# A change to a kernel

A Trainium2 kernel in Tile. Each change is traced through the code before it is run; then its result is given, and at the end why.

## The inputs

From the reference program:

~~~python
D_MODEL = 1024
BATCH = 1
SEQ = 1024
DEPTH = 1
DEC_BATCH = 8
DEC_SEQ = 8
PAST_LEN = 8192
PAGE_SIZE = 128
D_FF = 2816
POOL_WINDOWS = (2, 4, 8, 16)
N_POOL_GROUPS = 4
POOL_WIDTH = D_MODEL
POOL_GROUP = POOL_WIDTH // N_POOL_GROUPS
POOL_HIST = 16 - 1
SSD_EXPAND = 2
D_INNER = SSD_EXPAND * D_MODEL
SSD_HEAD_DIM = 64
N_SSD_HEADS = D_INNER // SSD_HEAD_DIM
N_SSD_GROUPS = 4
HEADS_PER_GROUP = N_SSD_HEADS // N_SSD_GROUPS
D_STATE = 128
CONV_WIDTH = 4
BC_DIM = N_SSD_GROUPS * D_STATE
CONV_DIM = D_INNER + 2 * BC_DIM
CHUNK = 128
N_BRANCHES = 2
IN_PROJ_DIM = POOL_WIDTH + D_INNER + CONV_DIM + N_SSD_HEADS + N_BRANCHES * D_MODEL
EPS = 1e-6
kernel_name = 'hybrid_pool_ssd_macaron_step'
~~~

The reference program's inputs, by name, type and shape:

~~~text
x_prompt: float32 [1, 1024, 1024]
x_sample: float32 [8, 8, 1024]
state_pool: float32 [1, 8, 15, 1024]
state_conv: float32 [1, 8, 3, 3072]
state_ssm: float32 [1, 8, 32, 64, 128]
norm_ffn1: float32 [1, 1024]
ffn1_w_in: float32 [1, 1024, 5632]
ffn1_w_out: float32 [1, 2816, 1024]
norm_mix: float32 [1, 1024]
w_in: float32 [1, 1024, 8224]
pool_w_group: float32 [1, 4, 256, 256]
pool_scale: float32 [1, 1024]
pool_w_out: float32 [1, 1024, 1024]
conv_w: float32 [1, 4, 3072]
conv_b: float32 [1, 3072]
dt_bias: float32 [1, 32]
a_log: float32 [1, 32]
d_skip: float32 [1, 32]
ssd_norm: float32 [1, 2048]
ssd_w_out: float32 [1, 2048, 1024]
w_o: float32 [1, 1024, 1024]
norm_ffn2: float32 [1, 1024]
ffn2_w_in: float32 [1, 1024, 5632]
ffn2_w_out: float32 [1, 2816, 1024]
norm_final: float32 [1024]
~~~

## The kernel

This version passes the check below. Parts that the changes do not touch are left out, as marked.

~~~python
from contextlib import ExitStack
import concourse.bass as bass
import concourse.tile as tile
from concourse import mybir
from concourse.masks import make_identity
from concourse._compat import with_exitstack
F32 = mybir.dt.float32
F32R = mybir.dt.float32r
AF = mybir.ActivationFunctionType
ALU = mybir.AluOpType
P = 128
D = 1024
KD = D // P
FF = 2816
NFF = FF // P
SEQ = 1024
NB, NT = 8, 8
NS = NB * NT
EPS = 1e-6
HIST = 15
CH = 128
NH, NG, HPG, HD, DS = 32, 4, 8, 64, 128
CONVD = 3072
OFF_U, OFF_Z, OFF_X, OFF_B, OFF_C = 0, 1024, 3072, 5120, 5632
OFF_DT, OFF_G0, OFF_G1 = 6144, 6176, 7200
HALVES = (0, 1)
NTOK = (512, 576)
PIECES = (((0, 512),), ((0, 288), (288, 576)))
FF_BLOCK = 4
N_ACT = 61
N_BIG = 3
N_W = 3
FFN_SHORT_FIRST = True
STEP = (6.5, 5.5)
STEP_S = 3.0
PACE = 2.5
@with_exitstack
def tile_hybrid_pool_ssd_macaron(
    ctx: ExitStack,
    tc: tile.TileContext,
    x_prompt, x_sample, state_pool, state_conv, state_ssm,
    norm_ffn1, ffn1_w_in, ffn1_w_out, norm_mix, w_in, pool_w_group, pool_scale, pool_w_out,
    conv_w, conv_b, dt_bias, a_log, d_skip, ssd_norm, ssd_w_out, w_o,
    norm_ffn2, ffn2_w_in, ffn2_w_out, norm_final,
    c_tri, c_strict, c_tri_s, c_strict_s, c_bsel, c_invcnt,
    y_prompt, y_sample, new_pool_p, new_conv_p, new_ssm_p, new_pool_s, new_conv_s, new_ssm_s,
):
    nc = tc.nc
    V, S, T, G = nc.vector, nc.scalar, nc.tensor, nc.gpsimd
    dma = nc.sync.dma_start
    cp = ctx.enter_context(tc.tile_pool(name="const", bufs=1))
    sp = ctx.enter_context(tc.tile_pool(name="work", bufs=2))
    pp = ctx.enter_context(tc.tile_pool(name="psum", bufs=8, space=bass.MemoryType.PSUM))
    dp = ctx.enter_context(tc.tile_pool(name="dram", bufs=1, space=bass.MemoryType.DRAM))
    uid = [0]
    def nm(s):
        uid[0] += 1
        return f"{s}_{uid[0]}"
    def act(shape=(P, 576), dt=F32, name="a"):
        return sp.tile(list(shape), dt, tag="act", bufs=N_ACT, name=nm(name))
    def big(dt=F32, name="b"):
        return sp.tile([P, 4, 576], dt, tag="big", bufs=N_BIG, name=nm(name))
    def small(shape, name="s", bufs=2, dt=F32):
        return sp.tile(list(shape), dt, tag=name, bufs=bufs, name=nm(name))
    def psum(tag="ps", name="ps"):
        return pp.tile([P, 512], F32, tag=tag, bufs=4, name=nm(name))
    pe = [0.0]
    chains = []
    class Chain:
        def __init__(self, gen, delay):
            self.gen, self.due, self.done = gen, pe[0] + delay, False
        def step(self):
            try:
                self.due = pe[0] + (next(self.gen) or 0.0)
            except StopIteration:
                self.done = True
                chains.remove(self)
    def start(gen, delay=0.0):
        c = Chain(gen, delay)
        chains.append(c)
        return c
    def later(delay, fn):
        def g():
            fn()
            return
            yield
        return start(g(), delay)
    def finish(c):
        while not c.done:
            c.step()
    def tick():
        while chains:
            c = min(chains, key=lambda q: q.due)
            if c.due > pe[0]:
                return
            c.step()
    def mm(out, lhsT, rhs, start=True, stop=True):
        T.matmul(out, lhsT, rhs, start=start, stop=stop)
        pe[0] += max(out.free_size(), 64) / 2400.0 * (1 if rhs.dtype == F32R else 4)
    def tr(out, in_, idn):
        T.transpose(out, in_, idn)
        pe[0] += 0.107
    def const(shape, src, name):
        t = cp.tile(list(shape), F32, tag=name, name=name)
        nc.scalar.dma_start(t, src)
        return t
    ident = cp.tile([P, P], F32, tag="ident", name="ident")
    make_identity(nc, ident)
    ones = cp.tile([P, P], F32, tag="ones", name="ones")
    G.memset(ones, 1.0)
    rows = []
    def row_vec(src1d, n):
        rows.append((src1d, n))
        return sum(r[1] for r in rows[:-1])
    i_g1 = row_vec(norm_ffn1[0], KD)
    i_gm = row_vec(norm_mix[0], KD)
    i_g2 = row_vec(norm_ffn2[0], KD)
    i_ps = row_vec(pool_scale[0], KD)
    i_sn = row_vec(ssd_norm[0], 16)
    i_cb = row_vec(conv_b[0], 24)
    i_cw = [row_vec(conv_w[0, j], 24) for j in range(2)]
    nr1 = sum(r[1] for r in rows)
    i_cw += [row_vec(conv_w[0, j], 24) for j in range(2, 4)]
    nr = sum(r[1] for r in rows)
    cols = cp.tile([P, nr], F32, tag="cols", name="cols")
    for lo_, hi_ in ((0, nr1), (nr1, nr)):
        rt = act((P, P), name="rows")
        at = 0
        for src, n in rows:
            if lo_ <= at < hi_:
                nc.scalar.dma_start(rt[at - lo_ : at - lo_ + n, :], src.rearrange("(k p) -> k p", p=P))
            at += n
        pt = psum("ps", "prow")
        T.transpose(pt[:, : hi_ - lo_], rt[: hi_ - lo_, :], ident[: hi_ - lo_, : hi_ - lo_])
        V.tensor_copy(cols[:, lo_:hi_], pt[:, : hi_ - lo_])
    cwh = cp.tile([P, 5, 24], F32, tag="cwh", name="cwh")
    for j in range(4):
        V.tensor_scalar_mul(cwh[:, j, :], cols[:, i_cw[j] : i_cw[j] + 24], 0.5)
    V.tensor_scalar_mul(cwh[:, 4, :], cols[:, i_cb : i_cb + 24], 0.5)
    tri = const((P, P), c_tri, "tri")
    strict = const((P, P), c_strict, "strict")
    tri_s = const((NS, NS), c_tri_s, "tri_s")
    strict_s = const((NS, NS), c_strict_s, "strict_s")
    bsel = const((NS, NB), c_bsel, "bsel")
    invcnt = const((P, 16), c_invcnt.partition_broadcast(P), "invcnt")
    dtb = const((NH, 1), dt_bias[0].rearrange("(h o) -> h o", o=1), "dtb")
    Abc = const((P, NH), a_log[0].partition_broadcast(P), "Abc")
    Dcol = cp.tile([P, 16], F32, tag="Dcol", name="Dcol")
    dsk = d_skip[0].rearrange("(q h) -> h q", h=2)
    for hh in range(2):
        nc.scalar.dma_start(Dcol[hh * HD : (hh + 1) * HD, :], dsk[hh].partition_broadcast(HD))
    S.activation(Abc, Abc, AF.Exp)
    V.tensor_scalar_mul(Abc, Abc, -1.0)
    xdtp = []
    for i in range(2):
        t = cp.tile([P, 4, 2, P], F32, tag=f"xdtp{i}", name=f"xdtp{i}")
        G.memset(t, 0.0)
        xdtp.append(t)
    xdt_n = [0]
    xspill = [[dp.tile([P, NTOK[h]], F32, tag=f"xs{h}_{m}", name=f"xspill{h}_{m}") for m in range(KD)] for h in HALVES]
    accd = [[dp.tile([P, NTOK[h]], F32, tag=f"ac{h}_{m}", name=f"accd{h}_{m}") for m in range(KD)] for h in HALVES]
    acs_d = [dp.tile([4, NH, CH], F32, tag=f"acsd{h}", name=f"acsd{h}") for h in HALVES]
    acs_sd = dp.tile([NH, NS], F32, tag="acssd", name="acssd")
    cd_sd = dp.tile([NH, NB], F32, tag="cdsd", name="cdsd")
    def load_w(w, k0, nk, c0, ncol=P):
        raw, wh, wl = (sp.tile([P, 4 * P], d, tag=t, bufs=N_W, name=nm(t))[:, : nk * ncol]
                       for t, d in (("wraw", F32), ("wh", F32R), ("wl", F32R)))
        dma(raw.rearrange("p (k c) -> p k c", c=ncol),
            w[k0 * P : (k0 + nk) * P, c0 : c0 + ncol].rearrange("(k p) c -> p k c", p=P))
        S.activation(wh, raw, AF.Copy)
        V.tensor_tensor(wl, raw, wh.bitcast(F32), op=ALU.subtract)
        return wh.rearrange("p (k c) -> p k c", c=ncol), wl.rearrange("p (k c) -> p k c", c=ncol)
    def products(out, Wh, Wl, kk, cs, xs, k, nk):
        for ps_, (W, lo_) in enumerate(((Wh, False), (Wh, True), (Wl, False))):
            for (h, fh, fl), pts in zip(xs, out):
                X = (fl if lo_ else fh)[k]
                for pt, (a, b) in zip(pts, PIECES[h]):
                    mm(pt[:, : b - a], W[:, kk, cs], X[:, a:b],
                       start=(k == 0 and ps_ == 0), stop=(k == nk - 1 and ps_ == 2))
    def banks(xs, tag, name):
        return [[psum(tag, name) for _ in PIECES[x[0]]] for x in xs]
    def dense(w, rk0, nk, c0, xs, tag="pd", name="pd"):
        out = banks(xs, tag, name)
        for kb in range(0, nk, 4):
            n4 = min(4, nk - kb)
            wh, wl = load_w(w, rk0 + kb, n4, c0)
            for kk in range(n4):
                products(out, wh, wl, kk, slice(0, P), xs, kb + kk, nk)
                tick()
        return out
    def dense2(w, rk0, c0, xs, tags=("pd", "pd"), name="pd"):
        wh, wl = load_w(w, rk0, 2, c0, 2 * P)
        for j in range(2):
            out = banks(xs, tags[j], name)
            for k in range(2):
                products(out, wh, wl, k, slice(j * P, (j + 1) * P), xs, k, 2)
            yield out
            tick()
    def split(src, hi, lo, scale=1.0):
        S.activation(hi, src, AF.Identity, scale=scale)
        if isinstance(scale, float) and scale == 1.0:
            V.tensor_tensor(lo, src, hi.bitcast(F32), op=ALU.subtract)
        else:
            V.scalar_tensor_tensor(lo, src, scale, hi.bitcast(F32), op0=ALU.mult, op1=ALU.subtract)
    def newton(ss, fr):
        r, t = fr
        S.activation(r, ss, AF.Sqrt)
        V.reciprocal(r, r)
        V.tensor_tensor(t, r, r, op=ALU.mult)
        V.tensor_tensor(t, t, ss, op=ALU.mult)
        V.tensor_scalar(t, t, -0.5, 1.5, op0=ALU.mult, op1=ALU.add)
        V.tensor_tensor(r, r, t, op=ALU.mult)
    def rstd(tiles, h, count, out, pace=1.0):
        N = NTOK[h]
        nch = 4 + h
        s = act((P, N), name="ssq")
        for i, x in enumerate(tiles):
            if i == 0:
                S.activation(s, x, AF.Square)
            else:
                q = act((P, N), name="sq")
                S.activation(q, x, AF.Square)
                V.tensor_tensor(s, s, q, op=ALU.add)
            if i % 2:
                yield pace
        yield max(pace, 1.5)
        pt = psum("ps", "pss")
        for c in range(nch):
            n = P if c < 4 else NS
            mm(pt[:n, c : c + 1], s[:, c * P : c * P + n], ones[:, 0:1])
        sm = small((P, 3, 5), "rsm", 2)
        v = sm[:, 2, :nch]
        if h == 1:
            G.memset(sm[:, 2, 4:5], 1.0)
        V.tensor_scalar(sm[:, 2, :4], pt[:, :4], 1.0 / count, EPS, op0=ALU.mult, op1=ALU.add)
        if h == 1:
            V.tensor_scalar(sm[:NS, 2, 4:5], pt[:NS, 4:5], 1.0 / count, EPS, op0=ALU.mult, op1=ALU.add)
        newton(v, (sm[:, 0, :nch], sm[:, 1, :nch]))
        rb = act((P, 4, P), name="rb")
        rbs = small((NS, P), "rbs", 1) if h == 1 else None
        rbc = [rb[:, c, :] for c in range(4)] + [rbs]
        for c in range(nch):
            n = P if c < 4 else NS
            V.tensor_scalar_mul(rbc[c], ones[:n, :], sm[:n, 0, c : c + 1])
        yield 4.0
        r = act((P, N), name="r")
        for a, b in ((0, 4), (4, 5))[: 1 + h]:
            pt = psum("ps", "prb")
            for c in range(a, b):
                n = P if c < 4 else NS
                mm(pt[:, (c - a) * P : (c - a) * P + n], rbc[c], ident[:n, :n])
            S.copy(r[:, a * P : min(b * P, N)], pt[:, : min(b * P, N) - a * P])
        out.append(r)
        yield 1.5
    def norm_split(xt, h, gi, out, pace=1.0):
        N = NTOK[h]
        rr = []
        yield from rstd(xt, h, D, rr, pace)
        hi, lo = [], []
        for k in range(KD):
            a = act((P, N), F32R, "hi")
            b = act((P, N), F32R, "lo")
            t = act((P, N), name="xn")
            V.tensor_tensor(t, xt[k], rr[0], op=ALU.mult)
            split(t, a, b, cols[:, gi + k : gi + k + 1])
            hi.append(a)
            lo.append(b)
            yield pace
        out.append((h, hi, lo))
    def copied(out, pts, h):
        for pt, (a, b) in zip(pts, PIECES[h]):
            S.copy(out[:, a:b], pt[:, : b - a])
    def func(out, pts, h, f, scale=1.0):
        for pt, (a, b) in zip(pts, PIECES[h]):
            S.activation(out[:, a:b], pt[:, : b - a], f, scale=scale)
    def h_tiles(nb):
        room = []
        for _ in range(N_BIG):
            t = big(F32R, "hb")
            room += [t[:, j, :] for j in range(4)]
        while len(room) < 4 * nb:
            room.append(act((P, 576), F32R, "hs"))
        out = []
        for h in HALVES:
            t = [[room.pop(0)[:, : NTOK[h]] for _ in range(nb)] for _ in range(2)]
            out.append((h, t[0], t[1]))
        return out
    def ffn(xt, xs, wi, wo, before, after, first_out=lambda: None):
        blocks = [(b0, min(FF_BLOCK, NFF - b0)) for b0 in range(0, NFF, FF_BLOCK)]
        if FFN_SHORT_FIRST:
            blocks = [(0, NFF % FF_BLOCK)] + [(b, FF_BLOCK) for b in range(NFF % FF_BLOCK, NFF - FF_BLOCK, FF_BLOCK)]
            blocks += [(NFF - FF_BLOCK, FF_BLOCK // 2), (NFF - FF_BLOCK // 2, FF_BLOCK // 2)]
        for i, (b0, nb) in enumerate(blocks):
            hp = h_tiles(nb)
            for grp in ((0,), (1,)) if i == 0 else (HALVES,):
                if i == 0:
                    before(grp[0])
                gx = [xs[h] for h in grp]
                for j in range(nb):
                    ff = b0 + j
                    pg = dense(wi, 0, KD, ff * P, gx, "pd", "pg")
                    sg = []
                    for h, pts in zip(grp, pg):
                        g_ = act((P, NTOK[h]), name="g")
                        func(g_, pts, h, AF.Silu)
                        sg.append(g_)
                    pu = dense(wi, 0, KD, FF + ff * P, gx, "ps", "pu")
                    for h, pts, g_ in zip(grp, pu, sg):
                        for pt, (a, b) in zip(pts, PIECES[h]):
                            V.tensor_tensor(g_[:, a:b], g_[:, a:b], pt[:, : b - a], op=ALU.mult)
                        split(g_, hp[h][1][j], hp[h][2][j])
            last = i == len(blocks) - 1
            if i == 0:
                first_out()
            for grp in ((0,), (1,)) if last else (HALVES,):
                for m in range(KD):
                    po = dense(wo, b0, nb, m * P, [hp[h] for h in grp], ("pd", "ps")[m % 2], "po")
                    for h, pts in zip(grp, po):
                        x_ = xt[h][m]
                        for pt, (a, b) in zip(pts, PIECES[h]):
                            V.scalar_tensor_tensor(x_[:, a:b], pt[:, : b - a], 0.5, x_[:, a:b],
                                                   op0=ALU.mult, op1=ALU.add)
                if last:
                    after(grp[0])
    xt = [None, None]
    xs = [None, None]
    def tok_rstd(src, n):
        ss = small((P, 4), "fss", 3)
        for q in range(2):
            junk = act((P, 512), name="junk")
            S.activation(junk[:n], src[q][:n], AF.Square, accum_out=ss[:n, q : q + 1])
        V.tensor_tensor(ss[:n, 2:3], ss[:n, 0:1], ss[:n, 1:2], op=ALU.add)
        V.tensor_scalar(ss[:n, 2:3], ss[:n, 2:3], 1.0 / D, EPS, op0=ALU.mult, op1=ALU.add)
        fr = small((P, 2), "fr", 3)
        newton(ss[:n, 2:3], (fr[:n, 0:1], fr[:n, 1:2]))
        return fr[:n, 0:1]
    def feature_major(h, src, k, put):
        q, c = k // 4, (k % 4) * P
        pt = psum("ps", "ptx")
        for i in range(4):
            tr(pt[:, i * P : (i + 1) * P], src[i][q][:, c : c + P], ident)
        put(pt, 0, 512)
        if h == 1:
            pt = psum("ps", "ptx")
            tr(pt[:, :NS], src[4][q][:NS, c : c + P], ident[:NS, :NS])
            put(pt[:, :NS], 512, 576)
    def load_x(h, raws):
        N = NTOK[h]
        blocks = [(x_prompt[0, (4 * h + i) * P : (4 * h + i + 1) * P, :], P) for i in range(4)]
        if h == 1:
            blocks.append((x_sample.rearrange("b t d -> (b t) d"), NS))
        for src, n in blocks:
            t = [act((P, 512), name="xin") for _ in range(2)]
            for q in range(2):
                dma(t[q][:n, :], src[:, q * 512 : (q + 1) * 512])
            raws.append(t)
        yield 0.2
        xn = []
        for (src, n), t in zip(blocks, raws):
            r = tok_rstd(t, n)
            xn.append([act((P, 512), name="xnt") for _ in range(2)])
            for q in range(2):
                V.tensor_scalar_mul(xn[-1][q][:n], t[q][:n], r)
            yield 0.5
        hi, lo = [], []
        for k in range(KD):
            a_, b_ = act((P, N), F32R, "hi"), act((P, N), F32R, "lo")
            def put(pt, a, b):
                split(pt[:, : b - a], a_[:, a:b], b_[:, a:b], cols[:, i_g1 + k : i_g1 + k + 1])
            feature_major(h, xn, k, put)
            hi.append(a_)
            lo.append(b_)
            yield 0.5
        xs[h] = (h, hi, lo)
    def load_res(h, raws):
        xt[h] = []
        for k in range(KD):
            x_ = act((P, NTOK[h]), name="x")
            def put(pt, a, b):
                (V.tensor_copy if k % 2 else S.copy)(x_[:, a:b], pt[:, : b - a])
            feature_major(h, raws, k, put)
            xt[h].append(x_)
            yield 1.0
    ch, raws, hn = {}, ([], []), []
    def before1(h):
        if h == 0:
            finish(start(load_x(0, raws[0])))
            ch["b"] = start(load_x(1, raws[1]), 1.0)
            ch["ra"] = start(load_res(0, raws[0]), 8.0)
        else:
            finish(ch["b"])
            finish(ch["ra"])
            ch["rb"] = start(load_res(1, raws[1]), 3.0)
    def after1(h):
        if h == 0:
            ch["hn"] = start(norm_split(xt[0], 0, i_gm, hn))
        for m in range(KD):
            dma(xspill[h][m], xt[h][m])
    def first_out():
        finish(ch["rb"])
    ffn(xt, xs, ffn1_w_in[0], ffn1_w_out[0], before1, after1, first_out)
    finish(ch["hn"])
    W = w_in[0]
    uhist = cp.tile([P, KD, HIST], F32, tag="uhist", name="uhist")
    chist = cp.tile([P, 24, 3], F32, tag="chist", name="chist")
    hstate = [None] * NG
    wg = pool_w_group[0]
    def reload(h):
        t = []
        for m in range(KD):
            x_ = act((P, NTOK[h]), name="xr")
            dma(x_, xspill[h][m])
            t.append(x_)
        return t
    def evac_raw(pts, h, raw, off, raws, offs):
        if h == 0:
            S.copy(raw[:, off : off + 512], pts[0][:, :512])
            return
        S.copy(raw[:, off : off + 288], pts[0][:, :288])
        S.copy(raw[:, off + 288 : off + 512], pts[1][:, :224])
        S.copy(raws[:, :, offs : offs + NT], pts[1][:, 224:288].rearrange("p (b t) -> p b t", t=NT))
    def mix_dt(h, xs, out):
        N = NTOK[h]
        nch = 4 + h
        n = nch * NH
        pd = dense(W, 0, KD, OFF_DT, xs, name="pdt")[0]
        dfm = act((NH, N), name="dfm")
        for pt, (a, b) in zip(pd, PIECES[h]):
            S.activation(dfm[:, a:b], pt[:NH, : b - a], AF.Identity, bias=dtb)
        def chain():
# ... lines 431 to 443 left out
            dt = small((P, 160), "dt", 2)[:, :n]
            xx = x_[:, :n]
            S.activation(e, xx, AF.Abs)
            S.activation(e, e, AF.Exp, scale=-1.0)
            V.tensor_scalar_add(s, e, 2.0)
            V.reciprocal(s, s)
# ... lines 450 to 456 left out
            V.scalar_tensor_tensor(dt, e, 2.0, q, op0=ALU.mult, op1=ALU.add)
            V.tensor_tensor(dA.rearrange("p (c h) -> p c h", h=NH), dt.rearrange("p (c h) -> p c h", h=NH),
                            Abc.unsqueeze(1).broadcast_to([P, nch, NH]), op=ALU.mult)
            yield 12
            acs = small((P, 160), "acs", 2)[:, :n]
            dtd = small((P, 160), "dtd", 2)[:, :n]
            cd = small((P, 128), "cd", 2)
            pa = psum("ps", "pacs")
            mm(pa[:, 0:128], tri, dA[:, :128])
            mm(pa[:, 128:256], strict, dA[:, :128])
            mm(pa[:, 256:384], ones, dA[:, :128])
            mm(pa[:, 384:512], dA[:, :128], tri)
            afm = act((P, P), name="afm")
            V.tensor_copy(acs[:, :128], pa[:, 0:128])
            S.activation(dtd[:, :128], pa[:, 128:256], AF.Exp)
            S.activation(cd, pa[:, 256:384], AF.Exp)
            V.tensor_copy(afm, pa[:, 384:512])
            dma(acs_d[h].rearrange("c h l -> (c h) l"), afm)
            V.tensor_tensor(dtd[:, :128], dtd[:, :128], dt[:, :128], op=ALU.mult)
            cdp = None
            if h == 1:
                ps_ = psum("ps", "pacss")
                ds_ = dA[:NS, 128:160]
                mm(ps_[:NS, 0:32], tri_s, ds_)
                mm(ps_[:NS, 32:64], strict_s, ds_)
                mm(ps_[:NH, 64:128], ds_, tri_s)
                mm(ps_[:NH, 128:136], ds_, bsel)
                V.tensor_copy(acs[:NS, 128:160], ps_[:NS, 0:32])
                S.activation(dtd[:NS, 128:160], ps_[:NS, 32:64], AF.Exp)
                V.tensor_tensor(dtd[:NS, 128:160], dtd[:NS, 128:160], dt[:NS, 128:160], op=ALU.mult)
                sfm = act((NH, 128), name="sfm")
                V.tensor_copy(sfm[:, 0:64], ps_[:NH, 64:128])
                S.activation(sfm[:, 64:72], ps_[:NH, 128:136], AF.Exp)
                dma(acs_sd, sfm[:, 0:64])
                dma(cd_sd, sfm[:, 64:72])
                cdp = small((P, 16, NB), "cdp", 1)
                csrc = cd_sd.rearrange("(q h) b -> h q b", h=2)
                for hh in range(2):
                    dma(cdp[hh * HD : (hh + 1) * HD], csrc[hh].partition_broadcast(HD))
            out.extend([dt, acs, dtd, cd, cdp])
        return start(chain())
    def mix_pool(h, xs, sin):
        N = NTOK[h]
        if h == 1:
            ost = [act((79, 512), name="ost") for _ in range(2)]
        fh, fl = [None] * KD, [None] * KD
        dh, dl = [None] * KD, [None] * KD
        def u_tile(k):
            w = 2 << (k // 2)
            raws = None
            if h == 1:
                raws = act((P, NB, HIST + NT), name="urs")
                pt = psum("ps", "puh")
                tr(pt[:, :120], sin[k // 4][:, (k % 4) * P : (k % 4 + 1) * P], ident[:120, :120])
                S.copy(raws[:, :, :HIST], pt[:, :120].rearrange("p (b r) -> p b r", r=HIST))
# ... lines 512 to 520 left out
            else:
                st = small((P, 79), "ust", 2)
                V.tensor_copy(st[:, :HIST], raw[:, 512 : 512 + HIST])
                V.tensor_copy(st[:, HIST:].rearrange("p (b t) -> p b t", t=NT), raws[:, :, HIST:])
                def put():
                    pt = psum("ps", "pust")
                    tr(pt[:79, :P], st, ident)
                    S.copy(ost[k // 4][:, (k % 4) * P : (k % 4 + 1) * P], pt[:79, :P])
                later(4, put)
            dh[k], dl[k] = act((P, N), F32R, "dh"), act((P, N), F32R, "dl")
            dd = act((P, N), name="dd")
            cur, curs = raw, raws
            sh = 1
            while sh < w:
# ... lines 535 to 537 left out
                if h == 1:
                    nxs = act((P, NB, HIST + NT), name="uss")
                    V.tensor_tensor(nxs[:, :, 2 * sh - 1 :], curs[:, :, 2 * sh - 1 :],
                                    curs[:, :, sh - 1 : HIST + NT - sh], op=ALU.add)
                    curs = nxs
                cur = nx
                sh *= 2
            V.scalar_tensor_tensor(dd[:, :512], cur[:, HIST:], 1.0 / w, raw[:, HIST:], op0=ALU.mult, op1=ALU.subtract)
            if h == 0:
                V.tensor_tensor(dd[:, : w - 1], cur[:, HIST : HIST + w - 1], invcnt[:, : w - 1], op=ALU.mult)
                V.tensor_tensor(dd[:, : w - 1], dd[:, : w - 1], raw[:, HIST : HIST + w - 1], op=ALU.subtract)
            else:
                V.scalar_tensor_tensor(dd[:, 512:].rearrange("p (b t) -> p b t", t=NT), curs[:, :, HIST:], 1.0 / w,
                                       raws[:, :, HIST:], op0=ALU.mult, op1=ALU.subtract)
            split(dd, dh[k], dl[k])
        def group(gi):
            sl = slice(gi * 2, gi * 2 + 2)
            for j, pg in enumerate(dense2(wg[gi], 0, 0, [(h, dh[sl], dl[sl])], name="pgm")):
                m = gi * 2 + j
                fh[m], fl[m] = act((P, N), F32R, "fh"), act((P, N), F32R, "fl")
                for pt, (a, b) in zip(pg[0], PIECES[h]):
                    split(pt[:, : b - a], fh[m][:, a:b], fl[m][:, a:b], cols[:, i_ps + m : i_ps + m + 1])
        t0 = [None] * KD
        def gate(m):
            pg = dense(W, 0, KD, OFF_G0 + m * P, xs, name="pg0")[0]
            t0[m] = act((P, N), name="t0")
            func(t0[m], pg, h, AF.Tanh, 0.5)
        for gi in range(4):
            u_tile(2 * gi)
            u_tile(2 * gi + 1)
            if gi:
                group(gi - 1)
        gate(0)
        gate(1)
        group(3)
        gate(2)
        if h == 1:
            def put():
                for q in range(2):
                    cs = slice(q * 512, (q + 1) * 512)
                    dma(new_pool_p[0, 0, :, cs], ost[q][:HIST, :])
                    for b in range(NB):
                        dma(new_pool_s[0, b, 7:HIST, cs], ost[q][HIST + b * NT : HIST + (b + 1) * NT, :])
                dma(new_pool_s[0, :, 0:7, :], state_pool[0, :, 8:HIST, :])
# ... lines 582 to 589 left out
    def conv_tile(h, xs, ct, out, hs, st, si):
        N = NTOK[h]
        pc = dense(W, 0, KD, OFF_X + ct * P, xs, name="pc")[0]
        raw = act((P, 3 + 512), name="craw")
        raws = small((P, NB, 3 + NT), "crs", 2) if h == 1 else None
# ... lines 595 to 615 left out
        V.scalar_tensor_tensor(out, th, 1.0, t, op0=ALU.add, op1=ALU.mult)
    def proj_group(h, xs, g):
        N = NTOK[h]
# ... lines 619 to 629 left out
            def hist():
                pt = psum("ps", "pch")
                for i in range(6):
                    s_ = cin2[:, i * P : (i + 1) * P] if i < 2 else cin[:, (i - 2) * P : (i - 1) * P]
                    tr(pt[:, i * 24 : (i + 1) * 24], s_, ident[:24, :24])
                V.tensor_copy(hist6.rearrange("p i r -> p (i r)"), pt[:, :144])
# ... lines 636 to 641 left out
        if h == 1:
            def put():
                o1, o2 = act((27, 512), name="co1"), act((27, 256), name="co2")
                p1, p2 = psum("ps", "pco1"), psum("ps", "pco2")
                for i in range(2):
                    tr(p2[:27, i * P : (i + 1) * P], st[:, i, :], ident)
                for i in range(4):
                    tr(p1[:27, i * P : (i + 1) * P], st[:, 2 + i, :], ident)
                S.copy(o1, p1[:27, :512])
                S.copy(o2, p2[:27, :256])
                cs_ = new_conv_s[0].rearrange("b r c -> (b r) c")
                for dst, rs in ((new_conv_p[0, 0], slice(0, 3)), (cs_, slice(3, 27))):
                    dma(dst[:, g * 512 : (g + 1) * 512], o1[rs, :])
                    dma(dst[:, 2048 + g * P : 2048 + (g + 1) * P], o2[rs, 0:128])
                    dma(dst[:, 2560 + g * P : 2560 + (g + 1) * P], o2[rs, 128:256])
            later(6, put)
        return Bf, Cf, xs4
    def ssd_a(h, g, c, Bf, Cf, xs4, dts):
        dt, acs, dtd, cd, cdp = dts
        smp = c == 4
        L = NS if smp else CH
        t0 = 512 if smp else c * CH
        tok = slice(t0, t0 + L)
        hc = c * NH + g * HPG
        hcs = slice(hc, hc + HPG)
        nq = 1 if smp else 2
        hq = HPG // nq
# ... lines 669 to 679 left out
        for j in range(4):
            tr(px[:L, j * P : (j + 1) * P], xs4[:, j, tok], ident)
        pb = psum("ps", "pcb")
        mm(pb[:L, 0:L], Bf[:, tok], Cf[:, tok])
        tr(pb[:L, 128:256], Bf[:, tok], ident)
        cbm = small((P, P), "cbm", 2)
        V.tensor_tensor(cbm[:L, :L], pb[:L, :L], tri_s if smp else tri, op=ALU.mult)
        btok = small((P, P), "btok", 2)
        S.copy(btok[:L, :], pb[:L, 128:256])
        xp = xdtp[xdt_n[0] % 2]
        xdt_n[0] += 1
        xpo = xp.rearrange("p q h c -> p q (h c)")
        xpo = bass.AP(tensor=xpo.tensor, offset=xpo.offset, ap=[xpo.ap[0], [256, 4], [192, 2], [1, HD]])[:L]
        pxv = px[:L, :].rearrange("p (q h d) -> p q h d", h=2, d=HD)
        dtv = dt[:L, hcs].rearrange("p (q h) -> p q h", h=2).unsqueeze(3).broadcast_to([L, 4, 2, HD])
        V.tensor_tensor(xpo, pxv, dtv, op=ALU.mult)
        xd = act((P, 512), name="xd")
        V.tensor_tensor(xd[:L, :].rearrange("p (h d) -> p h d", d=HD), px[:L, :].rearrange("p (h d) -> p h d", d=HD),
                        dtd[:L, hcs].unsqueeze(2).broadcast_to([L, HPG, HD]), op=ALU.mult)
        ea = act((P, 4, L), name="ea")
        for q, ab in enumerate(abs_):
            av = ab.rearrange("p (q h) l -> p q h l", h=2)
            ev = ea[:, q * (hq // 2) : (q + 1) * (hq // 2), :]
            for hh in range(2):
                S.activation(ev[hh * HD : (hh + 1) * HD], av[hh * HD : (hh + 1) * HD, :, hh, :], AF.Exp)
            for i in range(hq):
                V.tensor_scalar(ab[:L, i, :], ab[:L, i, :], acs[:L, hc + q * hq + i : hc + q * hq + i + 1], 0.0,
                                op0=ALU.subtract, op1=ALU.min)
            S.activation(ab[:L], ab[:L], AF.Exp)
            V.tensor_tensor(ab[:L], ab[:L], cbm[:L, :L].unsqueeze(1).broadcast_to([L, hq, L]), op=ALU.mult)
        return abs_, xp, xd, ea, btok, L, tok
    def ssd_b(h, g, c, a, Cf, y4, dts):
        dt, acs, dtd, cd, cdp = dts
        abs_, xp, xd, ea, btok, L, tok = a
        smp = c == 4
        hc = c * NH + g * HPG
        hcs = slice(hc, hc + HPG)
        ysl = y4[:, :, tok]
        first = h == 0 and c == 0
        hold = hstate[g]
        if smp:
            bblk = [act((NS, 4, P), name="bblk") for _ in range(2)]
            for i in range(2):
                V.tensor_tensor(bblk[i], btok[:NS, :].unsqueeze(1).broadcast_to([NS, 4, P]),
                                bsel[:, i * 4 : i * 4 + 4].unsqueeze(2).broadcast_to([NS, 4, P]), op=ALU.mult)
            po = psum("ps", "pyos")
            units = [(pr, bh) for pr in range(4) for bh in range(2)]
            def src(u):
                gp = g * 4 + u[0]
                return state_ssm[0, u[1] * 4 : u[1] * 4 + 4, 2 * gp : 2 * gp + 2].rearrange("b h p n -> (h p) b n")
            def load(u):
                t = act((P, 4, P), name="h0")
                dma(t, src(u))
                return t
            def turn(h0):
                pt = psum("ps", "ph0T")
                for b in range(4):
                    tr(pt[:, b * P : (b + 1) * P], h0[:, b, :], ident)
                hT = act((P, 4, P), name="h0T")
                S.copy(hT.rearrange("p b n -> p (b n)"), pt)
                return hT
# ... lines 741 to 766 left out
        py = psum("ps", "pyd")
# ... lines 768 to 789 left out
    def ssd_group(h, g, Bf, Cf, xs4, y4, dts):
        N = NTOK[h]
# ... lines 792 to 820 left out
    def gating(h, g, y4, z4, out):
        N = NTOK[h]
# ... lines 823 to 838 left out
    def mix_half(h, hn, prep_next):
        N = NTOK[h]
        xs = [hn]
        acc2 = [None] * KD
        t1 = [None] * KD
        def z_tiles(g):
            z4 = []
            for j in range(4):
                pz = dense(W, 0, KD, OFF_Z + (g * 4 + j) * P, xs, name="pz")[0]
                z = act((P, N), name="z")
                func(z, pz, h, AF.Tanh, 0.5)
                for pt, (a, b) in zip(pz, PIECES[h]):
                    V.scalar_tensor_tensor(z[:, a:b], z[:, a:b], 1.0, pt[:, : b - a], op0=ALU.add, op1=ALU.mult)
                z4.append(z)
            return z4
        def ssd_out(g, yn):
            for m in range(KD):
                pb = dense(ssd_w_out[0], g * 4, 4, m * P, [yn], name="pso")[0]
                if g == 0:
                    acc2[m] = act((P, N), name="acc2")
                for pt, (a, b) in zip(pb, PIECES[h]):
                    if g == 0:
                        S.copy(acc2[m][:, a:b], pt[:, : b - a])
                    else:
                        V.tensor_tensor(acc2[m][:, a:b], acc2[m][:, a:b], pt[:, : b - a], op=ALU.add)
        def gate1(m):
            pg = dense(W, 0, KD, OFF_G1 + m * P, xs, name="pg1")[0]
            t1[m] = act((P, N), name="t1")
            func(t1[m], pg, h, AF.Tanh, 0.5)
# ... lines 868 to 894 left out
        def merge_head():
            for m in range(KD):
                ac = act((P, N), name="ac")
                dma(ac, accd[h][m])
                V.scalar_tensor_tensor(acc2[m], t1[m], 1.0, acc2[m], op0=ALU.add, op1=ALU.mult)
                V.tensor_tensor(acc2[m], acc2[m], ac, op=ALU.add)
                yield 1.5
# ... lines 902 to 905 left out
        ch = start(merge_head())
# ... lines 907 to 930 left out
    def prep_b():
        return start(norm_split(reload(1), 1, i_gm, hb, PACE))
    def prep_a2():
        xt[0] = reload(0)
        return start(norm_split(xt[0], 0, i_g2, ha2, PACE))
    c, _ = mix_half(0, hn[0], prep_b)
    finish(c)
    c, xt[1] = mix_half(1, hb[0], prep_a2)
# ... lines 939 to 942 left out
    def before2(h):
        if h == 1:
            finish(cb)
            xs2[1] = hb2[0]
# ... lines 947 to 951 left out
        blocks = [(y_prompt[0, (4 * h + i) * P : (4 * h + i + 1) * P, :], i * P, P) for i in range(4)]
# ... lines 953 to 955 left out
        for dst, c0, n in blocks:
# ... lines 957 to 969 left out
    def after2(h):
        fin.append(start(final(h)))
# ... lines 972 to 974 left out
_INS = ['x_prompt', 'x_sample', 'state_pool', 'state_conv', 'state_ssm', 'norm_ffn1', 'ffn1_w_in',
# ... lines 976 to 978 left out
_OUTS = [((1, 1024, 1024), 'float32'), ((8, 8, 1024), 'float32'), ((1, 1, 15, 1024), 'float32'),
         ((1, 1, 3, 3072), 'float32'), ((1, 1, 32, 64, 128), 'float32'), ((1, 8, 15, 1024), 'float32'),
         ((1, 8, 3, 3072), 'float32'), ((1, 8, 32, 64, 128), 'float32')]
def _constants():
    import numpy as np
    i = np.arange(128)
    tri = (i[:, None] <= i[None, :]).astype(np.float32)
    strict = (i[:, None] > i[None, :]).astype(np.float32)
    j = np.arange(64)
    same = j[:, None] // 8 == j[None, :] // 8
    tri_s = (same & (j[:, None] <= j[None, :])).astype(np.float32)
    strict_s = (same & (j[:, None] > j[None, :])).astype(np.float32)
    bsel = (j[:, None] // 8 == np.arange(8)[None, :]).astype(np.float32)
    inv = (1.0 / np.arange(1, 17)).astype(np.float32)
    return {"tri": tri, "strict": strict, "tri_s": tri_s, "strict_s": strict_s, "bsel": bsel, "invcnt": inv}
def kernel(**inputs):
# ... lines 995 to 1002 left out
    for name, a in named:
        arrays[f"in_{name}_dram"] = a
        args.append(nc.dram_tensor(f"in_{name}_dram", a.shape, _mybir.dt.from_np(a.dtype), kind="ExternalInput").ap())
    for i, (shape, dtype) in enumerate(_OUTS):
        dt = _mybir.dt.from_np(_np.dtype(dtype))
        args.append(nc.dram_tensor(f"out_{i}_dram", shape, dt, kind="ExternalOutput").ap())
# ... lines 1009 to 1013 left out
~~~

## The check

Each version is built for the chip and then run in the instruction-level simulator with its race detector on. The run must end, and the outputs must be finite and agree with the reference within bounds. A version can fail by a data race, a semaphore race, a deadlock, NaN or inf, wrong values, a read of memory that it has not written, or a refusal by the build. The simulator fills memory that was never written with NaN and refuses most reads of bytes that still belong to an earlier tile. Tile gives a tile its slot at its first write; tiles of one tag take their slots in the order in which the code first writes them, while other ready work may be reordered; a deadlock over slots is found when the kernel is built.

## Change 1, to the kernel above

~~~diff
--- before.py
+++ after.py
@@ -26,14 +26,16 @@
 HALVES = (0, 1)
 NTOK = (512, 576)
 PIECES = (((0, 512),), ((0, 288), (288, 576)))
-FF_BLOCK = 4
+FF_BLOCKS = (3, 4, 4, 4, 4, 3)
 N_ACT = 61
 N_BIG = 3
 N_W = 3
-FFN_SHORT_FIRST = True
 STEP = (6.5, 5.5)
 STEP_S = 3.0
 PACE = 2.5
+X1_AT = 0.0
+HP = 100
+CONST_AT = 60.0
 @with_exitstack
 def tile_hybrid_pool_ssd_macaron(
     ctx: ExitStack,
@@ -113,6 +115,7 @@
         rows.append((src1d, n))
         return sum(r[1] for r in rows[:-1])
     i_g1 = row_vec(norm_ffn1[0], KD)
+    nr0 = KD
     i_gm = row_vec(norm_mix[0], KD)
     i_g2 = row_vec(norm_ffn2[0], KD)
     i_ps = row_vec(pool_scale[0], KD)
@@ -123,40 +126,47 @@
     i_cw += [row_vec(conv_w[0, j], 24) for j in range(2, 4)]
     nr = sum(r[1] for r in rows)
     cols = cp.tile([P, nr], F32, tag="cols", name="cols")
-    for lo_, hi_ in ((0, nr1), (nr1, nr)):
+    def load_cols(lo_, hi_):
         rt = act((P, P), name="rows")
         at = 0
         for src, n in rows:
             if lo_ <= at < hi_:
-                nc.scalar.dma_start(rt[at - lo_ : at - lo_ + n, :], src.rearrange("(k p) -> k p", p=P))
+                (dma if lo_ else nc.scalar.dma_start)(rt[at - lo_ : at - lo_ + n, :], src.rearrange("(k p) -> k p", p=P))
             at += n
+        yield 8
         pt = psum("ps", "prow")
-        T.transpose(pt[:, : hi_ - lo_], rt[: hi_ - lo_, :], ident[: hi_ - lo_, : hi_ - lo_])
+        tr(pt[:, : hi_ - lo_], rt[: hi_ - lo_, :], ident[: hi_ - lo_, : hi_ - lo_])
         V.tensor_copy(cols[:, lo_:hi_], pt[:, : hi_ - lo_])
     cwh = cp.tile([P, 5, 24], F32, tag="cwh", name="cwh")
-    for j in range(4):
-        V.tensor_scalar_mul(cwh[:, j, :], cols[:, i_cw[j] : i_cw[j] + 24], 0.5)
-    V.tensor_scalar_mul(cwh[:, 4, :], cols[:, i_cb : i_cb + 24], 0.5)
-    tri = const((P, P), c_tri, "tri")
-    strict = const((P, P), c_strict, "strict")
-    tri_s = const((NS, NS), c_tri_s, "tri_s")
-    strict_s = const((NS, NS), c_strict_s, "strict_s")
-    bsel = const((NS, NB), c_bsel, "bsel")
-    invcnt = const((P, 16), c_invcnt.partition_broadcast(P), "invcnt")
-    dtb = const((NH, 1), dt_bias[0].rearrange("(h o) -> h o", o=1), "dtb")
-    Abc = const((P, NH), a_log[0].partition_broadcast(P), "Abc")
+    tri = cp.tile([P, P], F32, tag="tri", name="tri")
+    strict = cp.tile([P, P], F32, tag="strict", name="strict")
+    tri_s = cp.tile([NS, NS], F32, tag="tri_s", name="tri_s")
+    strict_s = cp.tile([NS, NS], F32, tag="strict_s", name="strict_s")
+    bsel = cp.tile([NS, NB], F32, tag="bsel", name="bsel")
+    invcnt = cp.tile([P, 16], F32, tag="invcnt", name="invcnt")
+    dtb = cp.tile([NH, 1], F32, tag="dtb", name="dtb")
+    Abc = cp.tile([P, NH], F32, tag="Abc", name="Abc")
     Dcol = cp.tile([P, 16], F32, tag="Dcol", name="Dcol")
-    dsk = d_skip[0].rearrange("(q h) -> h q", h=2)
-    for hh in range(2):
-        nc.scalar.dma_start(Dcol[hh * HD : (hh + 1) * HD, :], dsk[hh].partition_broadcast(HD))
-    S.activation(Abc, Abc, AF.Exp)
-    V.tensor_scalar_mul(Abc, Abc, -1.0)
-    xdtp = []
-    for i in range(2):
-        t = cp.tile([P, 4, 2, P], F32, tag=f"xdtp{i}", name=f"xdtp{i}")
-        G.memset(t, 0.0)
-        xdtp.append(t)
+    xdtp = [cp.tile([P, 4, 2, P], F32, tag=f"xdtp{i}", name=f"xdtp{i}") for i in range(2)]
     xdt_n = [0]
+    def load_consts():
+        yield from load_cols(nr0, nr1)
+        yield from load_cols(nr1, nr)
+        for t, src in ((tri, c_tri), (strict, c_strict), (tri_s, c_tri_s), (strict_s, c_strict_s), (bsel, c_bsel),
+                       (invcnt, c_invcnt.partition_broadcast(P)), (dtb, dt_bias[0].rearrange("(h o) -> h o", o=1)),
+                       (Abc, a_log[0].partition_broadcast(P))):
+            dma(t, src)
+        dsk = d_skip[0].rearrange("(q h) -> h q", h=2)
+        for hh in range(2):
+            dma(Dcol[hh * HD : (hh + 1) * HD, :], dsk[hh].partition_broadcast(HD))
+        for t in xdtp:
+            G.memset(t, 0.0)
+        yield 12
+        for j in range(4):
+            V.tensor_scalar_mul(cwh[:, j, :], cols[:, i_cw[j] : i_cw[j] + 24], 0.5)
+        V.tensor_scalar_mul(cwh[:, 4, :], cols[:, i_cb : i_cb + 24], 0.5)
+        S.activation(Abc, Abc, AF.Exp)
+        V.tensor_scalar_mul(Abc, Abc, -1.0)
     xspill = [[dp.tile([P, NTOK[h]], F32, tag=f"xs{h}_{m}", name=f"xspill{h}_{m}") for m in range(KD)] for h in HALVES]
     accd = [[dp.tile([P, NTOK[h]], F32, tag=f"ac{h}_{m}", name=f"accd{h}_{m}") for m in range(KD)] for h in HALVES]
     acs_d = [dp.tile([4, NH, CH], F32, tag=f"acsd{h}", name=f"acsd{h}") for h in HALVES]
@@ -167,8 +177,9 @@
                        for t, d in (("wraw", F32), ("wh", F32R), ("wl", F32R)))
         dma(raw.rearrange("p (k c) -> p k c", c=ncol),
             w[k0 * P : (k0 + nk) * P, c0 : c0 + ncol].rearrange("(k p) c -> p k c", p=P))
-        S.activation(wh, raw, AF.Copy)
-        V.tensor_tensor(wl, raw, wh.bitcast(F32), op=ALU.subtract)
+        with tc.high_priority(HP):
+            S.activation(wh, raw, AF.Copy)
+            V.tensor_tensor(wl, raw, wh.bitcast(F32), op=ALU.subtract)
         return wh.rearrange("p (k c) -> p k c", c=ncol), wl.rearrange("p (k c) -> p k c", c=ncol)
     def products(out, Wh, Wl, kk, cs, xs, k, nk):
         for ps_, (W, lo_) in enumerate(((Wh, False), (Wh, True), (Wl, False))):
@@ -267,9 +278,9 @@
             lo.append(b)
             yield pace
         out.append((h, hi, lo))
-    def copied(out, pts, h):
+    def scaled(out, pts, h, r):
         for pt, (a, b) in zip(pts, PIECES[h]):
-            S.copy(out[:, a:b], pt[:, : b - a])
+            V.tensor_tensor(out[:, a:b], pt[:, : b - a], r[:, a:b], op=ALU.mult)
     def func(out, pts, h, f, scale=1.0):
         for pt, (a, b) in zip(pts, PIECES[h]):
             S.activation(out[:, a:b], pt[:, : b - a], f, scale=scale)
@@ -285,11 +296,11 @@
             t = [[room.pop(0)[:, : NTOK[h]] for _ in range(nb)] for _ in range(2)]
             out.append((h, t[0], t[1]))
         return out
-    def ffn(xt, xs, wi, wo, before, after, first_out=lambda: None):
-        blocks = [(b0, min(FF_BLOCK, NFF - b0)) for b0 in range(0, NFF, FF_BLOCK)]
-        if FFN_SHORT_FIRST:
-            blocks = [(0, NFF % FF_BLOCK)] + [(b, FF_BLOCK) for b in range(NFF % FF_BLOCK, NFF - FF_BLOCK, FF_BLOCK)]
-            blocks += [(NFF - FF_BLOCK, FF_BLOCK // 2), (NFF - FF_BLOCK // 2, FF_BLOCK // 2)]
+    def ffn(xt, xs, wi, wo, before, after, rs=None):
+        blocks, b0 = [], 0
+        for nb in FF_BLOCKS:
+            blocks.append((b0, nb))
+            b0 += nb
         for i, (b0, nb) in enumerate(blocks):
             hp = h_tiles(nb)
             for grp in ((0,), (1,)) if i == 0 else (HALVES,):
@@ -298,20 +309,30 @@
                 gx = [xs[h] for h in grp]
                 for j in range(nb):
                     ff = b0 + j
+                    first = rs is not None and i == 0 and j == 0
                     pg = dense(wi, 0, KD, ff * P, gx, "pd", "pg")
+                    if first:
+                        pu = dense(wi, 0, KD, FF + ff * P, gx, "ps", "pu")
                     sg = []
                     for h, pts in zip(grp, pg):
                         g_ = act((P, NTOK[h]), name="g")
-                        func(g_, pts, h, AF.Silu)
+                        if rs:
+                            scaled(g_, pts, h, rs(h))
+                            S.activation(g_, g_, AF.Silu)
+                        else:
+                            func(g_, pts, h, AF.Silu)
                         sg.append(g_)
-                    pu = dense(wi, 0, KD, FF + ff * P, gx, "ps", "pu")
+                    if not first:
+                        pu = dense(wi, 0, KD, FF + ff * P, gx, "ps", "pu")
                     for h, pts, g_ in zip(grp, pu, sg):
-                        for pt, (a, b) in zip(pts, PIECES[h]):
-                            V.tensor_tensor(g_[:, a:b], g_[:, a:b], pt[:, : b - a], op=ALU.mult)
+                        if rs:
+                            u_ = act((P, NTOK[h]), name="u")
+                            scaled(u_, pts, h, rs(h))
+                            V.tensor_tensor(g_, g_, u_, op=ALU.mult)
+                        else:
+                            scaled(g_, pts, h, g_)
                         split(g_, hp[h][1][j], hp[h][2][j])
             last = i == len(blocks) - 1
-            if i == 0:
-                first_out()
             for grp in ((0,), (1,)) if last else (HALVES,):
                 for m in range(KD):
                     po = dense(wo, b0, nb, m * P, [hp[h] for h in grp], ("pd", "ps")[m % 2], "po")
@@ -334,71 +355,55 @@
         fr = small((P, 2), "fr", 3)
         newton(ss[:n, 2:3], (fr[:n, 0:1], fr[:n, 1:2]))
         return fr[:n, 0:1]
-    def feature_major(h, src, k, put):
-        q, c = k // 4, (k % 4) * P
-        pt = psum("ps", "ptx")
-        for i in range(4):
-            tr(pt[:, i * P : (i + 1) * P], src[i][q][:, c : c + P], ident)
-        put(pt, 0, 512)
-        if h == 1:
-            pt = psum("ps", "ptx")
-            tr(pt[:, :NS], src[4][q][:NS, c : c + P], ident[:NS, :NS])
-            put(pt[:, :NS], 512, 576)
-    def load_x(h, raws):
+    def load_x(h):
         N = NTOK[h]
-        blocks = [(x_prompt[0, (4 * h + i) * P : (4 * h + i + 1) * P, :], P) for i in range(4)]
-        if h == 1:
-            blocks.append((x_sample.rearrange("b t d -> (b t) d"), NS))
-        for src, n in blocks:
-            t = [act((P, 512), name="xin") for _ in range(2)]
+        xt[h] = [act((P, N), name=f"x{h}") for _ in range(KD)]
+        blocks = [(x_prompt[0, (4 * h + i) * P : (4 * h + i + 1) * P, :], i * P, P) for i in range(4)]
+        if h == 1:
+            blocks.append((x_sample.rearrange("b t d -> (b t) d"), 512, NS))
+        raws = []
+        for src, c0, n in blocks:
             for q in range(2):
-                dma(t[q][:n, :], src[:, q * 512 : (q + 1) * 512])
-            raws.append(t)
-        yield 0.2
-        xn = []
-        for (src, n), t in zip(blocks, raws):
-            r = tok_rstd(t, n)
-            xn.append([act((P, 512), name="xnt") for _ in range(2)])
+                t = act((P, 512), name="xin")
+                dma(t[:n, :], src[:, q * 512 : (q + 1) * 512])
+                raws.append(t)
+        yield 9.0 if h else 0.2
+        for i, (src, c0, n) in enumerate(blocks):
             for q in range(2):
-                V.tensor_scalar_mul(xn[-1][q][:n], t[q][:n], r)
-            yield 0.5
+                pt = psum("ps", "ptx")
+                for k in range(4):
+                    tr(pt[:, k * P : k * P + n], raws[2 * i + q][:n, k * P : (k + 1) * P], ident[:n, :n])
+                for k in range(4):
+                    (V.tensor_copy if k % 2 else S.copy)(xt[h][q * 4 + k][:, c0 : c0 + n], pt[:, k * P : k * P + n])
+            yield 0.8
         hi, lo = [], []
         for k in range(KD):
-            a_, b_ = act((P, N), F32R, "hi"), act((P, N), F32R, "lo")
-            def put(pt, a, b):
-                split(pt[:, : b - a], a_[:, a:b], b_[:, a:b], cols[:, i_g1 + k : i_g1 + k + 1])
-            feature_major(h, xn, k, put)
-            hi.append(a_)
-            lo.append(b_)
-            yield 0.5
+            a, b = act((P, N), F32R, "hi"), act((P, N), F32R, "lo")
+            split(xt[h][k], a, b, cols[:, i_g1 + k : i_g1 + k + 1])
+            hi.append(a)
+            lo.append(b)
+            yield 0.7
         xs[h] = (h, hi, lo)
-    def load_res(h, raws):
-        xt[h] = []
-        for k in range(KD):
-            x_ = act((P, NTOK[h]), name="x")
-            def put(pt, a, b):
-                (V.tensor_copy if k % 2 else S.copy)(x_[:, a:b], pt[:, : b - a])
-            feature_major(h, raws, k, put)
-            xt[h].append(x_)
-            yield 1.0
-    ch, raws, hn = {}, ([], []), []
+    ch, hn, r1 = {}, [], ([], [])
     def before1(h):
         if h == 0:
-            finish(start(load_x(0, raws[0])))
-            ch["b"] = start(load_x(1, raws[1]), 1.0)
-            ch["ra"] = start(load_res(0, raws[0]), 8.0)
+            finish(start(load_cols(0, nr0)))
+            finish(start(load_x(0)))
+            ch["r0"] = start(rstd(xt[0], 0, D, r1[0], 1.2))
+            ch["x1"] = start(load_x(1), X1_AT)
         else:
-            finish(ch["b"])
-            finish(ch["ra"])
-            ch["rb"] = start(load_res(1, raws[1]), 3.0)
+            finish(ch["x1"])
+            ch["r1"] = start(rstd(xt[1], 1, D, r1[1]))
+            start(load_consts(), CONST_AT)
+    def rs1(h):
+        finish(ch[f"r{h}"])
+        return r1[h][0]
     def after1(h):
         if h == 0:
             ch["hn"] = start(norm_split(xt[0], 0, i_gm, hn))
         for m in range(KD):
             dma(xspill[h][m], xt[h][m])
-    def first_out():
-        finish(ch["rb"])
-    ffn(xt, xs, ffn1_w_in[0], ffn1_w_out[0], before1, after1, first_out)
+    ffn(xt, xs, ffn1_w_in[0], ffn1_w_out[0], before1, after1, rs1)
     finish(ch["hn"])
     W = w_in[0]
     uhist = cp.tile([P, KD, HIST], F32, tag="uhist", name="uhist")
@@ -467,7 +472,7 @@
             mm(pa[:, 256:384], ones, dA[:, :128])
             mm(pa[:, 384:512], dA[:, :128], tri)
             afm = act((P, P), name="afm")
-            V.tensor_copy(acs[:, :128], pa[:, 0:128])
+            V.tensor_scalar_mul(acs[:, :128], pa[:, 0:128], -1.0)
             S.activation(dtd[:, :128], pa[:, 128:256], AF.Exp)
             S.activation(cd, pa[:, 256:384], AF.Exp)
             V.tensor_copy(afm, pa[:, 384:512])
@@ -481,7 +486,7 @@
                 mm(ps_[:NS, 32:64], strict_s, ds_)
                 mm(ps_[:NH, 64:128], ds_, tri_s)
                 mm(ps_[:NH, 128:136], ds_, bsel)
-                V.tensor_copy(acs[:NS, 128:160], ps_[:NS, 0:32])
+                V.tensor_scalar_mul(acs[:NS, 128:160], ps_[:NS, 0:32], -1.0)
                 S.activation(dtd[:NS, 128:160], ps_[:NS, 32:64], AF.Exp)
                 V.tensor_tensor(dtd[:NS, 128:160], dtd[:NS, 128:160], dt[:NS, 128:160], op=ALU.mult)
                 sfm = act((NH, 128), name="sfm")
@@ -552,7 +557,7 @@
             split(dd, dh[k], dl[k])
         def group(gi):
             sl = slice(gi * 2, gi * 2 + 2)
-            for j, pg in enumerate(dense2(wg[gi], 0, 0, [(h, dh[sl], dl[sl])], name="pgm")):
+            for j, pg in enumerate(dense2(wg[gi], 0, 0, [(h, dh[sl], dl[sl])], ("ps", "ps"), name="pgm")):
                 m = gi * 2 + j
                 fh[m], fl[m] = act((P, N), F32R, "fh"), act((P, N), F32R, "fl")
                 for pt, (a, b) in zip(pg[0], PIECES[h]):
@@ -703,10 +708,9 @@
             for hh in range(2):
                 S.activation(ev[hh * HD : (hh + 1) * HD], av[hh * HD : (hh + 1) * HD, :, hh, :], AF.Exp)
             for i in range(hq):
-                V.tensor_scalar(ab[:L, i, :], ab[:L, i, :], acs[:L, hc + q * hq + i : hc + q * hq + i + 1], 0.0,
-                                op0=ALU.subtract, op1=ALU.min)
-            S.activation(ab[:L], ab[:L], AF.Exp)
-            V.tensor_tensor(ab[:L], ab[:L], cbm[:L, :L].unsqueeze(1).broadcast_to([L, hq, L]), op=ALU.mult)
+                S.activation(ab[:L, i, :], ab[:L, i, :], AF.Exp, bias=acs[:L, hc + q * hq + i : hc + q * hq + i + 1])
+            V.scalar_tensor_tensor(ab[:L], ab[:L], 1.0, cbm[:L, :L].unsqueeze(1).broadcast_to([L, hq, L]),
+                                   op0=ALU.min, op1=ALU.mult)
         return abs_, xp, xd, ea, btok, L, tok
     def ssd_b(h, g, c, a, Cf, y4, dts):
         dt, acs, dtd, cd, cdp = dts
~~~

### Trace

1. Hunks in order.
- Constants: `FF_BLOCKS = (3, 4, 4, 4, 4, 3)` replaces `FF_BLOCK`; `X1_AT`, `HP`, `CONST_AT` are new.
- `load_cols` becomes a generator using tags `act` and `ps`, and fills a slice of `cols`.
- `load_consts` fills `cwh`, `tri`, `strict`, `Abc`, `Dcol`, `xdtp` and others late, from the sync queue.
- `load_w` wraps its cast and subtract in `tc.high_priority(HP)`.
- `copied` becomes `scaled`, a VectorE product of PSUM and SBUF.
- `ffn` takes `rs`; ffn1 normalises after its input matmuls.
- `load_x` transposes raw x, keeps it as residual `xt`, and splits it with the gain only; `feature_major` and `load_res` go.
- `before1`, `rs1` start and finish the new chains.
- `acs` is stored negated; `dense2` in `group` moves to tag `ps`.
- `ssd_a` uses Exp with a bias, then min and mult.

2. Do the blocks cover the feed-forward width? Starts are 0, 3, 7, 11, 15, 19; 19+3 = 22 = NFF. `h_tiles(3)` needs 2·2·3 = 12 pieces, exactly the three `big` tiles. `h_tiles(4)` needs 16, so four come from `act`. Every `wo` row block is used once.

3. Is the delayed normalisation the same arithmetic? Before, the moving operand was x·r·gain. Now `split(xt[h][k], a, b, cols[...])` gives x·gain, and r depends on the token only. A token is a column of the product, and `scaled` multiplies `pt[:, : b - a]` by `r[:, a:b]`, with r equal over all partitions. Silu follows the scaling, and `u_` is scaled too. The factor r thus enters both branches once, and the value is unchanged. Without `rs`, `scaled(g_, pts, h, g_)` reproduces the old product. Each has a single PSUM input and SBUF output, legal on VectorE.

4. Is r taken from the original x? `wo` of block 0 overwrites `xt`. `rs(h)` calls `finish(ch["r0"])` or `finish(ch["r1"])` at j=0 of block 0, ahead of every `wo` instruction. `ch["r1"]` is created in `before1(1)`, after `finish(ch["x1"])`, so `xt[1]` is complete. `out.append(r)` lies inside `rstd`, hence `r1[h][0]` exists after `finish`. Later calls return the same tile.

5. Does `load_x` put every element right? For h=0, i=0, q=0 the four transposes fill columns 0–511 of one bank, and k=0..3 go to `xt[0][0..3][:, 0:128]`. Middle trip, i=2, q=1: `raws[5]` to `xt[..][4..7][:, 256:384]`. Last, h=1, i=4: n=64, `raws[8]`, `raws[9]`, with bank columns k·128 to k·128+64, copied to 512:576. The sources stop at row 64 and `ident[:64,:64]` matches. All 576 columns of each tile are written before `split`.

6. Can holding `pg` and `pu` across `rs` starve PSUM? For h=1, `pg` takes two `pd` banks and `pu` two `ps` banks. `finish(ch["r1"])` then needs `pss`, then `prb` twice, each emptied by instructions that do not depend on `pu`. Two `ps` banks remain, so the chain advances. For h=0, `pu` holds one, leaving three for `ptx`, `pss` and `prb`; the `ptx` readers are copies into `xt[1]`. In later blocks, `pu` for both halves takes three banks and `prow` the fourth, released by its own copy.

7. Do 61 `act` slots suffice? Steady in ffn1: xt 16, hi/lo 32, r 2, hs 4 = 54. Add g 2, u up to 2, and `rows` 1 = 59. During block 0: xt 16, hi/lo 16 of half 0, `xin` 10, plus `ssq`, `sq`, `rb`, r and g, u: about 48; the second 16 hi/lo follow the copies that end `xin`, about 54. `rstd(1)` at 49 plus its four working tiles stays below 61. Every release precedes, in code order, the first write that needs it.

8. Do the late constants reach their readers? `load_cols(0, nr0)` is finished before `load_x(0)`, whose split reads `cols[:, 0:8]`. The second call covers rows 8 to 120, 112 rows, within `rt`; the third covers 48. `load_consts` is never finished explicitly, starting 60 µs after `before1(1)`. It steps only through `tick`, called after each `products`. One ff column costs 24·1088/2400 ≈ 10.9 µs for gate, the same for up; the five later blocks hold 19 such pairs, some 400 µs. The delays total 60+8+8+12 = 88 µs. So `cols[:, i_gm..]`, `cwh`, `Abc`, `dtb` and `xdtp` are all written in code before ffn1 ends and mix starts; Tile then orders the reads.

9. Could `tick` re-enter a running generator? `tick` is called from `dense` and `dense2`. The printed chains call `mm`, `tr`, DMAs and elementwise work only, and `rs` is called from `ffn` itself. No re-entry appears.

10. Does `tc.high_priority(HP)` break the weight slots? `raw`, `wh`, `wl` each have three slots; the subtract still reads `wh` and `raw`, tracked dependencies. First writes within a tag keep code order, and earlier matmuls release old slots without needing later weights. The method's own signature is not on the printed lines; the verdict does not lean on it.

11. Does `group` on `ps` hold too much? j=0 at h=1 opens two banks, `yield out` hands them to the consumer's `split`s, and only then come `tick` and j=1's two banks. Nothing is open while `tick` runs.

12. Is the sign of `acs` consistent? The positive form was used by `op0=ALU.subtract`; now the bias adds −acs for both prompt and sample columns. `afm` and `sfm` still copy the positive sums for the row form. Hidden parts of `ssd_b` and `ssd_group` also receive `acs`; they are left out.

13. Does dropping the inner clamp matter? Old: exp(min(d,0))·mask. New: min(exp(d),1)·mask, equal since exp is monotone. Above the diagonal d is positive and could exceed 88, giving +inf in `ab`. Then `op0=ALU.min` with 1.0 yields 1, and the mask 0 yields 0, not inf·0. The order min before mult closes the NaN. Whether d really overflows depends on inputs not printed; an inf would live only between the activation and the min. The stated requirement concerns outputs, yet this remains the exposed spot.

14. The bias is a [L,1] column at partition 0, a legal pointer operand by the Trainium skill's ScalarE page; `ea` reads the raw `ab` before it is overwritten, as before.

15. Removed names `copied`, `feature_major`, `load_res` have no printed user left; `final` and `gating` are partly left out.

16. Forecast: no certain fault was found. The riskiest new access is the unclamped Exp in `ssd_a`, closed by `op0=ALU.min, op1=ALU.mult`; next is the long-lived r, closed by `finish(ch[f"r{h}"])`. A pass is expected, with a transient inf the main residual risk.

Verdict before the run: it passes the check (chance of passing: 76 in 100).

### Result

The version produced NaN or inf.

~~~text
NonfiniteError: dt.float32@ab_1381_8792_set+128:[[512, 128], [1, 128]]_acted has 180 nonfinite elements, 1.0986328125%
~~~

## Trying a fix

Step 13 found it: `ab_1381_8792_set+128` with `[[512, 128], [1, 128]]` is `ab[:L, 1, :]`, written by the unclamped biased Exp, and 180 of its 16384 elements overflow. The activation's output itself is refused, so the clamp must precede Exp; ScalarE's Relu supplies it.

~~~diff
--- before.py
+++ after.py
@@ -473,5 +473,5 @@
             mm(pa[:, 384:512], dA[:, :128], tri)
             afm = act((P, P), name="afm")
-            V.tensor_scalar_mul(acs[:, :128], pa[:, 0:128], -1.0)
+            V.tensor_copy(acs[:, :128], pa[:, 0:128])
             S.activation(dtd[:, :128], pa[:, 128:256], AF.Exp)
             S.activation(cd, pa[:, 256:384], AF.Exp)
@@ -487,5 +487,5 @@
                 mm(ps_[:NH, 64:128], ds_, tri_s)
                 mm(ps_[:NH, 128:136], ds_, bsel)
-                V.tensor_scalar_mul(acs[:NS, 128:160], ps_[:NS, 0:32], -1.0)
+                V.tensor_copy(acs[:NS, 128:160], ps_[:NS, 0:32])
                 S.activation(dtd[:NS, 128:160], ps_[:NS, 32:64], AF.Exp)
                 V.tensor_tensor(dtd[:NS, 128:160], dtd[:NS, 128:160], dt[:NS, 128:160], op=ALU.mult)
@@ -709,7 +709,8 @@
                 S.activation(ev[hh * HD : (hh + 1) * HD], av[hh * HD : (hh + 1) * HD, :, hh, :], AF.Exp)
             for i in range(hq):
-                S.activation(ab[:L, i, :], ab[:L, i, :], AF.Exp, bias=acs[:L, hc + q * hq + i : hc + q * hq + i + 1])
-            V.scalar_tensor_tensor(ab[:L], ab[:L], 1.0, cbm[:L, :L].unsqueeze(1).broadcast_to([L, hq, L]),
-                                   op0=ALU.min, op1=ALU.mult)
+                S.activation(ab[:L, i, :], ab[:L, i, :], AF.Relu, scale=-1.0,
+                             bias=acs[:L, hc + q * hq + i : hc + q * hq + i + 1])
+            S.activation(ab[:L], ab[:L], AF.Exp, scale=-1.0)
+            V.tensor_tensor(ab[:L], ab[:L], cbm[:L, :L].unsqueeze(1).broadcast_to([L, hq, L]), op=ALU.mult)
         return abs_, xp, xd, ea, btok, L, tok
     def ssd_b(h, g, c, a, Cf, y4, dts):
~~~

With d the row sum minus the column sum, Relu gives max(-d, 0), and Exp with scale -1.0 gives exp(min(d, 0)), at most 1. The bias now needs the positive sum, so both stores of `acs` drop the sign. The subtraction stays on ScalarE and no tile is added. One more ScalarE instruction per `ab` changes the schedule slightly; a later fault that the stop hid, in values or ordering, is the remaining risk. Chance of passing: 85 in 100.

The patched version passed the check.

The run confirms that the clamp ahead of Exp cures the fault; the version was not run on a chip. Two sign changes are taken back, and Exp becomes a pass of its own; the per-head subtraction stays on ScalarE. That `+128` is `ab[:L, 1, :]` rests on the left-out allocation of `ab`, though hq·L = 512 agrees. The sign lines and Relu were tested only together.

## Why change 1 failed

The check lists "NaN or inf" as a fault of its own, and the message applies it to an activation's result, whatever later instructions do. Before the change, `op0=ALU.subtract, op1=ALU.min` with 0.0 kept every argument of Exp at or below 0. By the arithmetic, a chip would take min(inf, 1) = 1, times mask 0 = 0, so only the checker objects; that was not run.

The trace in hindsight. Step 13 went wrong. It found the place and the inf, then closed on "The order min before mult closes the NaN" and "The stated requirement concerns outputs". The first only protects what follows; the second overlooks that a transient inf is itself a failure under this check. It also left the size of d to unprinted inputs. The removed line, with its `op1=ALU.min` ahead of Exp, showed the former guard on the argument, and `tri` zeroing exactly the positive side showed why it was there: up to 127 accumulated steps of one sign can pass 88. Step 13 also names the wrong side: in `ab` the partition carries the column sum, and `tri` keeps i <= j, so d is positive below the diagonal, not above it.

Step 16 repeated the wrong closing by counting the late `op0=ALU.min` as the guard, though it did rank this place as riskiest. Step 12's sign check holds; the patched version stores the positive sum because its Relu negates the row form and adds the column form. Step 1 is wrong that the sync queue fills all the late tiles: `G.memset` zeroes `xdtp` and `V.tensor_scalar_mul` computes `cwh`; the failure does not turn on it.

To carry over. When a clamp is moved from before an Exp to after it, bound the Exp's argument over masked elements too: under a check that refuses inf on the way, a later min or mask does not save the intermediate result.
